# A change to a kernel

A Trainium2 kernel in raw Bass. Each change is traced through the code before it is run; then its result is given, and at the end why.

## The inputs

From the reference program:

~~~python
D_MODEL = 1024
BATCH = 1
SEQ = 256
DEPTH = 2
DEC_BATCH = 8
DEC_SEQ = 1
PAST_LEN = 2048
PAGE_SIZE = 128
N_AB = (DEPTH + 1) // 2
N_C = DEPTH // 2
D_A = D_MODEL // 2
A_GROUPS = 8
CONV_W = 3
HEAD_B = 64
D_B = D_MODEL // 2
H_B = D_B // HEAD_B
R_DECAY = 64
R_AAA = 64
R_GATE = 128
P_B = 3 * D_B + R_DECAY + R_AAA + R_GATE
P_AB = 3 * D_A + P_B
GN_EPS = 64e-5
D_C = D_MODEL
CHUNK = 128
C_GROUPS = 8
C_GROUP_CH = D_C // C_GROUPS
N_EXPERTS = 64
TOP_K = 8
N_GROUPS = 8
TOPK_GROUPS = 4
EXPERTS_PER_GROUP = N_EXPERTS // N_GROUPS
D_EXPERT = 256
D_SHARED = 256
ROUTE_SCALE = 2.5
EPS = 1e-6
kernel_name = 'hybrid_conv_rwkv7_gmlp_moe_adaln_step'
~~~

The reference program's inputs, by name, type and shape:

~~~text
x_prompt: float32 [1, 256, 1024]
x_sample: float32 [8, 1, 1024]
c_prompt: float32 [1, 1024]
c_sample: float32 [8, 1024]
state_conv: float32 [1, 8, 2, 512]
state_shift: float32 [1, 8, 1792]
state_wkv: float32 [1, 8, 8, 64, 64]
w_mod: float32 [2, 1024, 6144]
b_mod: float32 [2, 6144]
norm_g: float32 [2, 4, 1024]
ab_w_in: float32 [1, 1024, 3328]
ab_conv_w: float32 [1, 3, 512]
ab_mu: float32 [1, 1792]
ab_w0: float32 [1, 512]
ab_w_decay_up: float32 [1, 64, 512]
ab_a0: float32 [1, 512]
ab_a_up: float32 [1, 64, 512]
ab_g_up: float32 [1, 128, 512]
ab_k_k: float32 [1, 512]
ab_k_a: float32 [1, 512]
ab_r_k: float32 [1, 8, 64]
ab_gn_g: float32 [1, 512]
ab_gn_b: float32 [1, 512]
ab_w_out: float32 [1, 1024, 1024]
gm_w_in: float32 [1, 1024, 2048]
gm_b_in: float32 [1, 2048]
gm_ln_g: float32 [1, 1024]
gm_ln_b: float32 [1, 1024]
gm_w_s: float32 [1, 8, 128, 128]
gm_b_s: float32 [1, 8, 128]
gm_w_out: float32 [1, 1024, 1024]
moe_w_router: float32 [2, 1024, 64]
moe_b_router: float32 [2, 64]
moe_w_gate: float32 [2, 64, 1024, 256]
moe_w_up: float32 [2, 64, 1024, 256]
moe_w_down: float32 [2, 64, 256, 1024]
moe_ws_gate: float32 [2, 1024, 256]
moe_ws_up: float32 [2, 1024, 256]
moe_ws_down: float32 [2, 256, 1024]
~~~

## The kernel

This version passes the check below. Parts that the changes do not touch are left out, as marked.

~~~python
from contextlib import ExitStack
import numpy as np
import concourse.bass as bass
from concourse import mybir
F32 = mybir.dt.float32
ALU = mybir.AluOpType
ACT = mybir.ActivationFunctionType
AX = mybir.AxisListType
P = 128
D = 1024
DT = D // P
NPR, NSA = 256, 8
T = NPR + NSA
NSEQ = 1 + NSA
DA = DB = 512
H, HD = 8, 64
QT = DB // P
PB = 3 * DB + 256
PBT = PB // P
PROJ = 3 * DA + PB
PROJT = PROJ // P
CH = 64
NCH = NPR // CH
NE, DE = 64, 256
NG, TOPG = 8, 4
TR = T // 3
EPS, GN_EPS = 1e-6, 64e-5
ROUTE_SCALE = 2.5
BIG = 1e30
EMH = float(np.exp(-0.5))
NSMALL = 20
UNIT = 2048
MSLOTS = 5
ESLOTS = 12
ONE = 1
CAP = 64
MAXR = -(-T // CAP)
MOD_FIRST = 4
PROJ_ORDER = [12, 6, 7, 8, 9, 10, 11, 0, 1, 4, 5, 2, 3]
PROJ_TILE = [2 * u + i for u in PROJ_ORDER for i in range(2)]
MOD_PROJ = [[MOD_FIRST + u] for u in range(13)]
MOD_LATE = MOD_FIRST + sum(len(x) for x in MOD_PROJ)
NPAIR = NE // 2
EBODY = 4
NTURN = NPAIR // EBODY
PU = 6
RU = NPAIR * PU
SEL_R = NPAIR + 2
GAT_R = SEL_R // 2 * 16
XT_R = 2 * (NPAIR + 1)
CB_R = DT * (NPAIR + 1)
C_ID, C_ONE, C_BLK, C_UPS, C_UPI, C_LOS, C_LV0T, C_LV, C_S4 = 0, 128, 256, 384, 512, 640, 768, 896, 896 + 6 * 128
C_TRI = C_S4 + NSEQ
C_IOTA = C_TRI + 64
C_TOK = C_IOTA + T
C_UPT = C_TOK + 3
C_UPF = C_UPT + P
NCONST = C_UPF + P
# ... lines 59 to 84 left out
def build(nc, ins, outs):
# ... lines 86 to 91 left out
    vec_scratch = nc.dram_tensor("vec_scratch", (NSA, 6, DB), F32).ap()
    out_scratch = nc.dram_tensor("out_scratch", (NSA * H, HD), F32).ap()
    with ExitStack() as ctx:
        def sb(name, shape):
            return ctx.enter_context(nc.sbuf_tensor(name, shape, F32))
        def sem(name):
            return ctx.enter_context(nc.semaphore(name))
# ... lines 99 to 102 left out
        K = sb("K", [P, NCONST])
# ... lines 104 to 114 left out
        psum = ctx.enter_context(nc.psum_tensor("psum", [P, 8, 512], F32))
# ... lines 116 to 123 left out
            def __init__(self, base, size):
                self.base, self.at, self.size = base, 0, size
            def take(self, *shape):
                n = int(np.prod(shape))
                v = self.base[:, self.at:self.at + n]
                self.at += n
                assert self.at <= self.size, self.at
                if len(shape) == 2:
                    v = v.rearrange("p (a b) -> p a b", a=shape[0])
                if len(shape) == 3:
                    v = v.rearrange("p (a b c) -> p a b c", a=shape[0], b=shape[1])
                return v
# ... lines 136 to 150 left out
        PC = side_mem[:, 0:16].rearrange("p (c q) -> p c q", c=NCH)
# ... lines 152 to 166 left out
        XY = flat(26, 34)[:, 0:2048].rearrange("p (m h t) -> p m h t", m=2, h=H)
        X = XY[:, 0]
        Y = (XY[:, 1], flat(52, 56)[:, 0:1024].rearrange("p (h t) -> p h t", h=H))
        Z = flat(34, 38)[:, 0:1024].rearrange("p (h t) -> p h t", h=H)
# ... lines 171 to 187 left out
        ACT_NORMS, DVE_NORMS = (2, 4, 6), (0, 1, 3, 5, 7)
        def squares(k):
            return arena[:, 12 * T:20 * T].rearrange("p (c t) -> p c t", c=DT) if k == 1 else hT
# ... lines 191 to 224 left out
        S = {}
        def signals(*names):
            for n in names:
                S[n] = sem(n)
# ... lines 229 to 247 left out
        h_rows = [nc.dram_tensor(f"h_rows{l}", (T, D), F32).ap() for l in range(2)]
        nrounds = ctx.enter_context(nc.sbuf_tensor("nrounds", [P, 2], mybir.dt.int32))
        rounds = sb("rounds", [P, 2])
        slot_idx = ctx.enter_context(nc.sbuf_tensor("slot_idx", [P, 4], mybir.dt.uint32))
        so_tok = s_tmp[0:NSA].rearrange("p i j -> p (i j)")[:, 0:DB]
        def gram_bank(g):
            return g % 4 if g < 4 or 10 <= g < 14 else 4 + g % 2 if g < 10 else 4 + g % 4
# ... lines 255 to 261 left out
        def half_units(k):
            for u in (2 * k, 2 * k + 1):
                mod_unit.append(len(mix_units))
                mix_units.append(("mod", wm[u // 24, :, :, u % 24 * 256:(u % 24 + 1) * 256], DT))
# ... lines 266 to 274 left out
        U_ABO = len(mix_units)
# ... lines 276 to 278 left out
        def shared_units(l):
            mix_units.append(("shg", moe_ws_gate[l].rearrange("(p c) f -> p c f", c=DT), DT))
            mix_units.append(("shu", moe_ws_up[l].rearrange("(p c) f -> p c f", c=DT), DT))
            mix_units.append(("shd", moe_ws_down[l].rearrange("(p j) n -> p j n", j=2), 2))
# ... lines 283 to 292 left out
        U_GMI, U_GMO = N0, N0 + 8
        U_SH = (N0 - 3, N1 - 3)
        def mix_view(n):
            kind, src, a = mix_units[n]
            return ring[:, n % MSLOTS, :].rearrange("p (a n) -> p a n", a=a)
        def eslot(j):
            return (j + PU) % ESLOTS
        block = ctx.enter_context(nc.Block())
        @block.sync
        def _(sp):
            def load(dst, src, s):
                sp.dma_start(dst, src).then_inc(S[s], 16)
# ... lines 305 to 308 left out
            def wait_used(n):
                kind, l = mix_units[n][0], int(n >= N0)
                if kind == "mod":
                    sp.wait_ge(S["mod_mm"], mod_unit.index(n) + 1)
                elif kind == "proj":
                    sp.wait_ge(S["proj_mm"], 2 * (proj_unit.index(n) + 1))
                elif kind == "gmi":
                    sp.wait_ge(S["z_mm1"], 2 * (n - U_GMI + 1))
                elif kind in ("abo", "gmo"):
                    sp.wait_ge(S["out_mm"], 8 * (l + 1))
                elif kind in ("shg", "shu"):
                    sp.wait_ge(S["sh_mm"], 2 * l + (1 if kind == "shg" else 2))
                else:
                    sp.wait_ge(S["shd_mm"], 8 * (l + 1))
            def mix_load(n):
                if n >= MSLOTS:
                    wait_used(n - MSLOTS)
                sp.dma_start(mix_view(n), mix_units[n][1]).then_inc(mload[n % MSLOTS], 16)
# ... lines 327 to 341 left out
            def expert_load(l, pair2, j):
                sp.dma_start(ring[:, eslot(j), :], expert_src(l, pair2 + (j // PU * 2 + j % 2), j % PU // 2)).then_inc(eload[eslot(j)], 16)
            def experts(l, last):
# ... lines 345 to 359 left out
                if l == 0:
                    sp.wait_ge(S["unit_used"], end * RU + ONE)
            def expert_src(l, e, kind):
                w = (moe_w_gate, moe_w_up, moe_w_down)[kind]
                src = w[l, e] if isinstance(e, int) else w[l, bass.ds(e, 1)].rearrange("o a b -> (o a) b")
                return src.rearrange("(p c) n -> p (c n)", p=P)
            def free_slots(l):
                for j in range(PU):
                    expert_load(l, 0, j)
                expert_load(l, 0, PU + MSLOTS)
# ... lines 370 to 383 left out
            def load(dst, src, s):
                pool.dma_start(dst, src).then_inc(S[s], 16)
# ... lines 386 to 433 left out
            def step(i):
                n[0] += 1
                i.then_inc(S["pool_step"], 1)
                pool.wait_ge(S["pool_step"], n[0])
# ... lines 438 to 441 left out
            def row_sums(out):
                for n in (32, 16, 8, 4, 2):
                    step(nc.gpsimd.tensor_tensor(t[:, :, 0:n], t[:, :, 0:n], t[:, :, n:2 * n], ALU.add))
                step(nc.gpsimd.tensor_tensor(out, t[:, :, 0], t[:, :, 1], ALU.add))
# ... lines 446 to 473 left out
                def gather(jj, count):
                    pool.wait_ge(S["idx"], count)
                    pool.sem_inc(S["gather_go"], 1)
                    pool.indirect_dma_start(xg[jj % 2].rearrange("p c d -> p (c d)"), None, h_rows[l],
                                            bass.IndirectOffsetOnAxis(slot_idx[:, jj:jj + 1], 0)).then_inc(S["gat_" + "ab"[jj % 2]], 16)
                def first_pairs(r):
                    for j in range(2):
                        if not isinstance(r, int):
                            pool.wait_ge(S["xt_mm"], r * XT_R)
                        gather(j, r * SEL_R + (j + 1))
# ... lines 484 to 508 left out
        def _(pe):
            def mm(out, lhsT, rhs, start=True, stop=True):
                return nc.tensor.matmul(out, lhsT, rhs, start=start, stop=stop)
            def tr(out, in_):
                return nc.tensor.transpose(out, in_, ident[0:in_.shape[0], 0:in_.shape[0]])
            def arrived(n):
                pe.wait_ge(mload[n % MSLOTS], 16 * (n // MSLOTS + 1))
            def sum_squares(k):
                for c in range(DT):
                    if k in ACT_NORMS:
                        pe.wait_ge(S["sq_act"], DT * ACT_NORMS.index(k) + c + 1)
                    else:
                        pe.wait_ge(S["sq_ready"], DT * DVE_NORMS.index(k) + c + 1)
                    last = mm(psum[:, 7, 0:T], ones, squares(k)[:, c, :], c == 0, c == DT - 1)
                last.then_inc(S["ss_mm"], 1)
# ... lines 524 to 528 left out
            def mod_turn(g):
                pe.wait_ge(S["mod_row"], 2 * (g + 1))
                if g >= 1:
                    pe.wait_ge(S["mod_set"], g)
                for c in range(DT):
                    last = mm(psum[:, 7, c * NSEQ:(c + 1) * NSEQ], mrow[:, c::DT], K[:, C_S4:C_S4 + NSEQ])
                last.then_inc(S["mod_tr"], 1)
            def mod_half(k):
                if k >= 1:
                    pe.wait_ge(S["mod_row"], k)
                if k % 2 == 0 and k not in (0, MOD_FIRST):
                    mod_turn(k // 2 - 1)
                for u in (2 * k, 2 * k + 1):
# ... lines 542 to 651 left out
            def side(a, h, t):
                return a[:, h if a.shape[1] == H else h // 2, t * P:(t + 1) * P]
            def gram_products(t, m):
                for hh in range(2):
                    g = t * 10 + m * 2 + hh
                    if 6 <= g < 10:
                        pe.wait_ge(S["gram_sb"], g - 1)
                    elif g >= 18:
                        pe.wait_ge(S["gram_sb"], g - 3)
                    for h in range(4 * hh, 4 * hh + 4):
                        last = mm(psum[:, gram_bank(g), (h % 4) * P:(h % 4 + 1) * P], side(pairs[m][0], h, t), side(pairs[m][1], h, t))
                    last.then_inc(S["gram_mm"], 1)
            def level_z(t, k):
                for hh in range(2):
                    n = t * 10 + (k - 1) * 2 + hh
                    if n >= 2:
                        pe.wait_ge(S["xy"], n - 1)
                    for h in range(4 * hh, 4 * hh + 4):
                        last = mm(psum[:, 2 * hh, (h % 4) * P:(h % 4 + 1) * P], L1[:, h, :], Y[t][:, h, :])
                    last.then_inc(S["z_mm"], 1)
            def level_d(t, k):
                for hh in range(2):
                    pe.wait_ge(S["z_sb"], t * 10 + (k - 1) * 2 + hh + 1)
                    for h in range(4 * hh, 4 * hh + 4):
                        last = mm(psum[:, 2 * hh, (h % 4) * P:(h % 4 + 1) * P], X[:, h, :], Z[:, h, :])
                    for h in range(4 * hh, 4 * hh + 4):
                        if k == 5:
                            break
                        last = mm(psum[:, 2 * hh + 1, (h % 4) * P:(h % 4 + 1) * P], Z[:, h, :], X[:, h, :])
                    last.then_inc(S["d_mm"], 1)
            def chunk_rhs(c):
                t, p0, par = c // 2, 64 * (c % 2), c % 2
                if c >= 1:
                    pe.wait_ge(S["s_sb"], c)
                for h in range(H):
                    o = psum[p0:p0 + 64, 6, h * 64:(h + 1) * 64]
                    if c >= 1:
                        mm(o, Az[:, h, c * CH:(c + 1) * CH], S0T[:, h // 2, :], True, False)
                    last = mm(o, L2T[:, h, p0:p0 + 64], Vz[:, par, t, h * 64:(h + 1) * 64], c == 0, True)
                last.then_inc(S["rhs_mm"], 1)
            def chunk_u(c):
                pe.wait_ge(S["rhs_sb"], c + 1)
                p0 = 64 * (c % 2)
                for h in range(H):
                    last = mm(psum[p0:p0 + 64, 7, h * 64:(h + 1) * 64], Y[c // 2][:, h, p0:p0 + 64], rhs_s[:, h * 64:(h + 1) * 64])
                last.then_inc(S["u_mm"], 1)
# ... lines 698 to 742 left out
            chunk_rhs(1)
            level_z(1, 3)
            chunk_u(1)
            level_d(1, 3)
            chunk_out(1)
            level_z(1, 4)
            pe.wait_ge(S["s_sb"], 2)
            gram_products(1, 2)
            level_d(1, 4)
            gram_products(1, 3)
            level_z(1, 5)
            gram_products(1, 4)
            level_d(1, 5)
            pe.wait_ge(S["gram_sb"], 20)
            pe.wait_ge(S["xy"], 20)
            for c in (2, 3):
                chunk_rhs(c)
                chunk_u(c)
                chunk_out(c)
            pe.wait_ge(S["s_sb"], NCH)
            for q in range(QT):
                last = tr(psum[0:64, 0, q * P:(q + 1) * P], S0T[:, q, :])
            last.then_inc(S["wkv_tr"], 1)
            pe.wait_ge(S["samp_in"], 16)
            for q in range(QT):
                last = tr(psum[:, 1, q * NSA:(q + 1) * NSA], so_tok[:, q * P:(q + 1) * P])
            last.then_inc(S["samp_tr"], 1)
            pe.wait_ge(S["wkv_sb"], 1)
            pe.wait_ge(S["samp_sb"], 1)
            for q in range(QT):
                last = mm(psum[:, q, 0:T], blk, outT[:, q, :])
            last.then_inc(S["gn_mm"], 1)
            arrived(U_ABO)
            arrived(U_ABO + 1)
            def mixer_a_part(tiles):
                for m in tiles:
                    for q in range(QT):
                        mm(psum[:, 4 + m, 0:T], mix_view(U_ABO + q // 2)[:, q % 2, m::DT], y_a[:, q, :], q == 0, False)
            mixer_a_part((0, 1))
            pe.wait_ge(S["gn_c"], 1)
            for q in range(QT):
                last = mm(psum[:, q, 0:T], blk, tmp[:, q, :])
            last.then_inc(S["gn_mm"], 1)
            mixer_a_part((2, 3))
            def output_product(l, u0, rhs):
                for u in range(4):
                    arrived(u0 + u)
                def add(m, sources):
                    for q in sources:
                        if l == 1 and m == 0:
                            pe.wait_ge(S["sg_ready"], q + 1)
                        last = mm(psum[:, (m + 4) % 8, 0:T], mix_view(u0 + q // 2)[:, q % 2, m::DT], rhs[:, q, :], q == 0, q == 7)
                    return last
                if l == 0:
                    pe.wait_ge(S["yab_ready"], 1)
                    for m in range(4):
                        add(m, (4, 5))
                    pe.wait_ge(S["yab_ready"], 2)
                for m in range(DT):
                    add(m, (6, 7) if l == 0 and m < 4 else range(8)).then_inc(S["out_mm"], 1)
            def moe(l):
                pe.wait_ge(S["h_ready"], 2 * l + 2)
                pe.wait_ge(S["h_act"], 2 * l + 1)
                for t in range(3):
                    for c in range(DT):
                        last = mm(psum[0:TR, 0, t * NE:(t + 1) * NE], hT[:, c, t * TR:(t + 1) * TR], router[:, l, c, :], c == 0, c == DT - 1)
                last.then_inc(S["logit_mm"], 1)
                for n in range(6):
                    if n >= 2:
                        pe.wait_ge(S["htr_sb"], 6 * l + n - 1)
                    for c in range(4):
                        last = tr(psum[0:TR, 2 + n % 2, c * P:(c + 1) * P], hT[:, (n % 2) * 4 + c, (n // 2) * TR:(n // 2 + 1) * TR])
                    last.then_inc(S["htr_mm"], 1)
                u0 = U_SH[l]
                def shared_in(b, n):
                    arrived(n)
                    for j in range(2):
                        for c in range(DT):
                            last = mm(psum[:, b + j, 0:T], mix_view(n)[:, c, j::2], hT[:, c, :], c == 0, c == DT - 1)
                    last.then_inc(S["sh_mm"], 1)
                shared_in(4, u0)
                pe.wait_ge(S["mask_ready"], l + 1)
                earlier = K[0:TR, C_UPT:C_UPT + TR]
                for t in range(3):
                    for s in range(t + 1):
                        last = mm(psum[0:TR, 1, t * NE:(t + 1) * NE], earlier if s == t else ones[0:TR, 0:TR],
                                  mask[0:TR, s, :], s == 0, s == t)
                for s in range(3):
                    last = mm(psum[0:TR, 1, 3 * NE:4 * NE], ones[0:TR, 0:TR], mask[0:TR, s, :], s == 0, s == 2)
                last.then_inc(S["rank_mm"], 1)
                shared_in(6, u0 + 1)
                pe.wait_ge(S["round_set"], l + 1)
                first = pe.value_load(nrounds[0:1, 0:1], min_val=1, max_val=MAXR) if l else 0
                end = pe.value_load(nrounds[0:1, l:l + 1], min_val=1, max_val=(l + 1) * MAXR)
                def slots(r, j):
                    pe.wait_ge(S["sel"], r * SEL_R + (j + 1))
                    for t in range(3):
                        mm(psum[:, 4, 0:1], slotsel[0:TR, t].rearrange("p a s -> p (a s)"), K[0:TR, C_TOK + t:C_TOK + t + 1], t == 0, t == 2)
                    for t in range(3):
                        last = mm(psum[:, 4, 2:4], slotsel[0:TR, t].rearrange("p a s -> p (a s)"), comb[0:TR, t, 2 * j:2 * j + 2], t == 0, t == 2)
                    last.then_inc(S["slot_mm"], 1)
                pe.wait_ge(S["sh_act"], l + 1)
                slots(first, 0)
                pe.wait_ge(S["htr_sb"], 6 * l + 6)
                pe.wait_ge(S["sh_hid"], l + 1)
                arrived(u0 + 2)
                for m in range(DT):
                    if m >= 2:
                        pe.wait_ge(S["shd_sb"], 8 * l + m - 1)
                    for j in range(2):
                        last = mm(psum[:, 2 + m % 2, 0:T], mix_view(u0 + 2)[:, j, m::DT], shid[:, j, :], j == 0, j == 1)
                    last.then_inc(S["shd_mm"], 1)
                    if m == 2:
                        slots(first, 1)
                pe.wait_ge(S["shd_sb"], 8 * l + 8)
                with pe.Fori(first, end) as r:
                    pe.wait_ge(S["gat_a"], r * GAT_R + 16)
                    pe.wait_ge(S["ht_sb"], r * NPAIR + ONE)
                    for half in range(2):
                        if half:
                            pe.wait_ge(S["xt_sb"], r * XT_R + 1)
                        for c in range(4):
                            last = tr(psum[:, 5, c * P:(c + 1) * P], xg[0][:, half * 4 + c, :])
                        last.then_inc(S["xt_mm"], 1)
                    with pe.Fori(0, NTURN) as i:
                        for b in range(EBODY):
                            done1 = r * NPAIR + i * EBODY + (b + 1)
                            nb = (b + 1) % 2
                            pe.wait_ge(S["gat_" + "ab"[nb]], r * GAT_R + i * 32 + 16 * ((b + 1) // 2 + 1))
                            pe.wait_ge(S["ht_sb"], done1 - 1 + ONE)
                            pe.wait_ge(S["xt_sb"], r * XT_R + i * 8 + (2 * b + 2))
                            for c in range(4):
                                last = tr(psum[:, 5, c * P:(c + 1) * P], xg[nb][:, c, :])
                            last.then_inc(S["xt_mm"], 1)
                            s0 = eslot((b % 2) * PU)
                            def put_back(c):
                                if b or c >= 2:
                                    pe.wait_ge(S["cb_add"], r * CB_R + i * 32 + (8 * b + c) - 1 + ONE)
                                else:
                                    pe.wait_ge(S["cb_add"], r * CB_R + i * 32 + ONE)
                                mm(psum[:, 6 + c % 2, 0:T], gout[:, c::DT], selT[(b + 3) % 4]).then_inc(S["cb_mm"], 1)
                            def product(kind, bank, inp):
                                for e in range(2):
                                    pe.wait_ge(eload[s0 + 2 * kind + e], r * (RU // ESLOTS * 16) + i * 32 + 16 * (b // 2 + 1))
                                for c in range(DT):
                                    for e in range(2):
                                        x = mm(psum[64 * e:64 * e + 64, bank, 0:DE], inp[:, c, 64 * e:64 * e + 64],
                                               ring[:, s0 + 2 * kind + e, c * DE:(c + 1) * DE], c == 0, c == DT - 1)
                                        if c == DT - 1:
                                            x.then_inc(S["unit_used"], 1)
                                    if kind == 1 and c in (1, 3, 5):
                                        put_back(c // 2)
                            pe.wait_ge(S["gsil"], done1 - 1 + ONE)
                            product(0, 0, xgT[b % 2])
                            pe.wait_ge(S["sel"], r * SEL_R + i * EBODY + (b + 3))
                            for t in range(3):
                                mm(psum[:, 4, 0:1], slotsel[0:TR, t].rearrange("p a s -> p (a s)"), K[0:TR, C_TOK + t:C_TOK + t + 1], t == 0, t == 2)
                            for t in range(3):
                                last = mm(psum[:, 4, 2:4], slotsel[0:TR, t].rearrange("p a s -> p (a s)"),
                                          comb[0:TR, t, bass.ds(i * 8 + (2 * b + 4), 2)], t == 0, t == 2)
                            last.then_inc(S["slot_mm"], 1)
                            pe.wait_ge(S["xt_sb"], r * XT_R + i * 8 + (2 * b + 3))
                            for c in range(4):
                                last = tr(psum[:, 5, c * P:(c + 1) * P], xg[nb][:, 4 + c, :])
                            last.then_inc(S["xt_mm"], 1)
                            pe.wait_ge(S["ghid"], done1 - 1 + ONE)
                            pe.wait_ge(S["os_a"], done1 - 1 + ONE)
                            pe.wait_ge(S["os_b"], done1 - 1 + ONE)
                            product(1, 1, xgT[b % 2])
                            for c in (3, 4, 5):
                                put_back(c)
                            pe.wait_ge(S["ghid"], done1 + ONE)
                            pe.wait_ge(S["xt_sb"], r * XT_R + i * 8 + (2 * b + 4))
                            for j in range(2):
                                last = tr(psum[:, 5, j * P:(j + 1) * P], ghid[:, j::2])
                            last.then_inc(S["ht_mm"], 1)
                            for c in (6, 7):
                                put_back(c)
                            pe.wait_ge(S["ht_sb"], done1 + ONE)
                            for e in range(2):
                                pe.wait_ge(eload[s0 + 4 + e], r * (RU // ESLOTS * 16) + i * 32 + 16 * (b // 2 + 1))
                            for n in range(2):
                                for j in range(2):
                                    for e in range(2):
                                        x = mm(psum[64 * e:64 * e + 64, 2 + n, :], ghT[:, j, 64 * e:64 * e + 64],
                                               ring[:, s0 + 4 + e, j * D + n * 512:j * D + n * 512 + 512], j == 0, j == 1)
                                        if n == 1 and j == 1:
                                            x.then_inc(S["unit_used"], 1)
                    pe.wait_ge(S["gat_b"], (r + 1) * GAT_R)
                    pe.wait_ge(S["os_a"], (r + 1) * NPAIR + ONE)
                    pe.wait_ge(S["os_b"], (r + 1) * NPAIR + ONE)
                    for c in range(DT):
                        pe.wait_ge(S["cb_add"], r * CB_R + (DT * NPAIR + max(c - 1, 0)) + ONE)
                        mm(psum[:, 6 + c % 2, 0:T], gout[:, c::DT], selT[3]).then_inc(S["cb_mm"], 1)
                    with pe.If(r + 1 < end):
                        slots(r + 1, 0)
                        slots(r + 1, 1)
            output_product(0, U_ABO, hT)
            pe.wait_ge(S["out_sb"], 4)
            sum_squares(1)
            sum_squares(2)
            moe(0)
            sum_squares(3)
            sum_squares(4)
            pe.wait_ge(S["h_ready"], 3)
            pe.wait_ge(S["h_act"], 2)
            def beside_u(pos):
                if pos == 2:
                    pe.wait_ge(S["gmisc_in"], 32)
                    for g in range(8):
                        last = tr(psum[:, 4 + g // 4, (g % 4) * P:(g % 4 + 1) * P], wsn[:, g, :])
                    last.then_inc(S["ws_tr"], 1)
                elif pos == 8:
                    pe.wait_ge(S["z_sb1"], 8)
                    for g in range(8):
                        last = mm(psum[:, 6, 0:T], ones, z[:, 8 + g, :], g == 0, g == 7)
                    last.then_inc(S["vmu_mm"], 1)
                elif pos == 10:
                    for g in range(8):
                        pe.wait_ge(S["vc_ready"], g + 1)
                        last = mm(psum[:, 7, 0:T], ones, gt1[:, g, :], g == 0, g == 7)
                    last.then_inc(S["vvar_mm"], 1)
                elif pos == 13:
                    pe.wait_ge(S["v_ready"], 1)
                    pe.wait_ge(S["ws_sb"], 1)
                    for t in range(2):
                        for g in range(8):
                            last = tr(psum[:, 2 + 2 * t + g // 4, (g % 4) * P:(g % 4 + 1) * P], z[:, 8 + g, t * P:(t + 1) * P])
                        last.then_inc(S["vt_tr"], 1)
                    for g in range(8):
                        last = tr(psum[0:NSA, 6 + g // 4, (g % 4) * P:(g % 4 + 1) * P], z[:, 8 + g, NPR:T])
                    last.then_inc(S["vt_tr"], 1)
                elif pos == 14:
                    for t in range(2):
                        pe.wait_ge(S["vt_sb"], t + 1)
                        for g in range(8):
                            last = mm(psum[:, 2 + 2 * t + g // 4, (g % 4) * P:(g % 4 + 1) * P], vtok[:, t, g * P:(g + 1) * P], wsT[:, g, :])
                        last.then_inc(S["sg_mm"], 1)
            for pos in range(16):
                n = U_GMI + pos // 2
                if pos % 2 == 0:
                    arrived(n)
                if pos >= 2:
                    pe.wait_ge(S["z_sb1"], pos - 1)
                for c in range(DT):
                    last = mm(psum[:, pos % 2, 0:T], mix_view(n)[:, c, (pos % 2) * P:(pos % 2 + 1) * P], hT[:, c, :], c == 0, c == DT - 1)
                last.then_inc(S["z_mm1"], 1)
                beside_u(pos)
            pe.wait_ge(S["vs_sb"], 1)
            output_product(1, U_GMO, z)
            pe.wait_ge(S["out_sb"], 12)
            sum_squares(5)
            sum_squares(6)
            moe(1)
            sum_squares(7)
            for n in range(6):
                half, t = n // 3, n % 3
                pe.wait_ge(S["y_done"], 3 * DT + 4 * (half + 1))
                if n >= 2:
                    pe.wait_ge(S["fin_sb"], n - 1)
                for c in range(4):
                    last = tr(psum[0:TR, n % 2, c * P:(c + 1) * P], xT[:, half * 4 + c, t * TR:(t + 1) * TR])
                last.then_inc(S["fin_tr"], 1)
        @block.scalar
        def _(act):
            def f(out, in_, func, **kw):
                return nc.scalar.activation(out, in_, func, **kw)
            def root(k):
                act.wait_ge(S["ss_mm"], k + 1)
                f(rstd[:, :], psum[:, 7, 0:T], ACT.Sqrt, bias=eps[:, 0:1]).then_inc(S["sd_ready"], 1)
            def pre(k):
                for c in range(DT):
                    act.wait_ge(S["y_done"], DT * (k // 2 - 1) + c + 1)
                    f(hT[:, c, :], xT[:, c, :], ACT.Square, scale=D ** -0.5).then_inc(S["sq_act"], 1)
                root(k)
                sh, sc = mod[:, k // 4, 3 * (k // 2 % 2)], mod[:, k // 4, 3 * (k // 2 % 2) + 1]
                act.wait_ge(S["norm_half"], k // 2)
                for c in range(4):
                    last = f(hT[:, c, 0:NPR], hT[:, c, 0:NPR], ACT.Identity, bias=sh[:, c, 0:1], scale=sc[:, c, 0:1])
                last.then_inc(S["h_act"], 1)
            act.wait_ge(S["c_in"], 32)
            f(ctok2[0:NSEQ, :], ctok[0:NSEQ, :], ACT.Silu).then_inc(S["silu_c"], 1)
            def mod_rows(k):
                act.wait_ge(S["mod_mm"], 2 * (k + 1))
                if k >= 2:
                    act.wait_ge(S["mod_tr"], k // 2)
                f(mrow[:, k % 2 * 512:(k % 2 + 1) * 512], psum[:, 6, :], ACT.Copy).then_inc(S["mod_row"], 1)
            mod_rows(0)
            mod_rows(1)
            root(0)
            mod_rows(2)
            mod_rows(3)
            def beside_projection(pos):
                if pos == 15:
                    act.wait_ge(S["small_in"], 16 * NSMALL)
                    act.wait_ge(S["mixed"], 1)
                    f(xm[0:64, 12, :], xm[0:64, 12, :], ACT.Tanh).then_inc(S["lora_in"], 1)
                    f(xm[:, 13, :], xm[:, 13, :], ACT.Sigmoid).then_inc(S["lora_in"], 1)
                elif pos == 16:
                    act.wait_ge(S["lora_mm"], 1)
                    for q in range(QT):
                        last = f(ld[:, q, :], psum[:, 2 + q, 0:T], ACT.Sigmoid, bias=w0[:, q:q + 1])
                    last.then_inc(S["lora_sb"], 1)
                elif pos == 17:
                    act.wait_ge(S["lora_mm"], 2)
                    for q in range(QT):
                        last = f(a_sig[:, q, :], psum[:, 2 + q, 0:T], ACT.Sigmoid, bias=a0[:, q:q + 1])
                    last.then_inc(S["lora_sb"], 1)
                elif pos == 18:
                    act.wait_ge(S["lora_mm"], 3)
                    f(g_t, psum[:, 2:6, 0:T], ACT.Copy).then_inc(S["lora_sb"], 1)
                elif pos == 20:
                    act.wait_ge(S["kkss_mm"], 1)
                    f(tmp, psum[:, 2:6, 0:T], ACT.Sqrt).then_inc(S["kknorm"], 1)
                elif pos == 21:
                    act.wait_ge(S["cs_ready"], 1)
                    f(px, px, ACT.Exp).then_inc(S["exp_step"], 1)
                    f(ld, cs, ACT.Exp, scale=-1.0).then_inc(S["exp_step"], 1)
                    act.wait_ge(S["exp_step"], 2)
                    f(cs, cs, ACT.Exp).then_inc(S["exp_ready"], 1)
            for pos in range(PROJT):
                m = PROJ_TILE[pos]
                if m == 0:
                    act.wait_ge(S["st_sb"], 2)
                    act.wait_ge(S["conv_out"], 16)
                act.wait_ge(S["proj_mm"], pos + 1)
                f(conv_in[:, m, :] if m < 12 else proj[:, m, :], psum[:, pos % 2, 0:T], ACT.Copy).then_inc(S["proj_sb"], 1)
# ... lines 1070 to 1090 left out
            def outputs(l, y):
                for m in range(DT):
                    act.wait_ge(S["out_mm"], 8 * l + m + 1)
                    f(y[:, m, :], psum[:, (m + 4) % 8, 0:T], ACT.Copy).then_inc(S["out_sb"], 1)
# ... lines 1095 to 1170 left out
        def _(dve):
            V = nc.vector
            done = [0]
            def v(i):
                done[0] += 1
                i.then_inc(S["vec"], 1)
                dve.wait_ge(S["vec"], done[0])
            def over(col, n):
                return col.unsqueeze(len(col.shape)).broadcast_to([*col.shape, n])
            def inverse_root(k):
                dve.wait_ge(S["ss_mm"], k + 1)
                dve.wait_ge(S["sd_ready"], k + 1)
                v(V.reciprocal(rstd[:, :], rstd[:, :]))
            def rms(k, src, tile_ready=None):
                for c in range(DT):
                    if tile_ready:
                        dve.wait_ge(S[tile_ready[0]], tile_ready[1] + c + 1)
                    V.scalar_tensor_tensor(squares(k)[:, c, :], src[:, c, :], 1.0 / D, src[:, c, :], ALU.mult, ALU.mult).then_inc(S["sq_ready"], 1)
                inverse_root(k)
            wide = lambda n=DT: rstd[:, :].unsqueeze(1).broadcast_to([P, n, T])
            def shift_samples(l, half):
                sh, sc = mod[:, l, 3 * half], mod[:, l, 3 * half + 1]
                v(V.tensor_tensor(hT[:, :, NPR:T], hT[:, :, NPR:T], sc[:, :, 1:NSEQ], ALU.mult))
                V.tensor_tensor(hT[:, :, NPR:T], hT[:, :, NPR:T], sh[:, :, 1:NSEQ], ALU.add)
            def shift_prompt(l, half, tiles):
                sh, sc = mod[:, l, 3 * half], mod[:, l, 3 * half + 1]
                for c in tiles:
                    last = V.tensor_scalar(hT[:, c, 0:NPR], hT[:, c, 0:NPR], sc[:, c, 0:1], sh[:, c, 0:1], ALU.mult, ALU.add)
                last.then_inc(S["h_ready"], 1)
            def pre(k, l, half):
                inverse_root(k)
                V.tensor_tensor(hT[:, 0:4, :], xT[:, 0:4, :], wide(4), ALU.mult).then_inc(S["norm_half"], 1)
                v(V.tensor_tensor(hT[:, 4:8, :], xT[:, 4:8, :], wide(4), ALU.mult))
                dve.wait_ge(S["norm_half"], k // 2)
                shift_samples(l, half)
                shift_prompt(l, half, range(4, DT))
            def post(k, l, half, y, tile_ready=None):
                rms(k, y, tile_ready)
                v(V.tensor_tensor(y, y, wide(), ALU.mult))
                g = mod[:, l, 3 * half + 2]
                v(V.tensor_tensor(y[:, :, NPR:T], y[:, :, NPR:T], g[:, :, 1:NSEQ], ALU.mult))
                V.tensor_tensor(xT[:, :, NPR:T], xT[:, :, NPR:T], y[:, :, NPR:T], ALU.add)
                for c in range(DT):
                    V.scalar_tensor_tensor(xT[:, c, 0:NPR], y[:, c, 0:NPR], g[:, c, 0:1], xT[:, c, 0:NPR], ALU.mult, ALU.add).then_inc(S["y_done"], 1)
                dve.wait_ge(S["y_done"], DT * (2 * l + half + 1))
# ... lines 1216 to 1331 left out
            def wide4(col):
                return K[:, col:col + P].unsqueeze(1).broadcast_to([P, 4, P])
            quad = lambda b: psum[:, b, :].rearrange("p (h t) -> p h t", h=4)
            gram = ((L1, C_LOS), None, (L2T, C_UPS), (R1T, C_UPI), (R2T, C_UPI))
            def gram_masks(t, m):
                dst, mask_ = gram[m]
                for hh in range(2):
                    g = t * 10 + m * 2 + hh
                    dve.wait_ge(S["gram_mm"], g + 1)
                    V.tensor_tensor(dst[:, 4 * hh:4 * hh + 4, :], quad(gram_bank(g)), wide4(mask_), ALU.mult).then_inc(S["gram_sb"], 1)
# ... lines 1342 to 1355 left out
            def level_z(t, k):
                for hh in range(2):
                    hs = slice(4 * hh, 4 * hh + 4)
                    dve.wait_ge(S["z_mm"], t * 10 + (k - 1) * 2 + hh + 1)
                    V.tensor_tensor(Z[:, hs], quad(2 * hh), wide4(C_LV + k * P), ALU.mult).then_inc(S["z_sb"], 1)
            def level_xy(t, k):
                for hh in range(2):
                    hs = slice(4 * hh, 4 * hh + 4)
                    n = t * 10 + (k - 1) * 2 + hh
                    dve.wait_ge(S["d_mm"], n + 1)
                    last = V.tensor_tensor(Y[t][:, hs], Y[t][:, hs], quad(2 * hh), ALU.subtract)
                    if k < 5:
                        last = V.tensor_tensor(X[:, hs], X[:, hs], quad(2 * hh + 1), ALU.subtract)
                    last.then_inc(S["xy"], 1)
                    dve.wait_ge(S["xy"], n + 1)
            def chunk_rhs(c):
                ps = slice(64 * (c % 2), 64 * (c % 2) + 64)
                dve.wait_ge(S["rhs_mm"], c + 1)
                V.tensor_copy(rhs_s[ps, :], psum[ps, 6, :]).then_inc(S["rhs_sb"], 1)
            def chunk_u(c):
                ps = slice(64 * (c % 2), 64 * (c % 2) + 64)
                dve.wait_ge(S["u_mm"], c + 1)
                V.tensor_scalar(Uz[ps, c % 2, :], psum[ps, 7, :], -1.0, None, ALU.mult).then_inc(S["u_sb"], 1)
# ... lines 1379 to 1383 left out
                if c == 0:
                    v(V.tensor_copy(S0T, s_ps))
                else:
                    v(V.tensor_tensor(S0T, S0T, s_ps, ALU.add))
                V.tensor_tensor(S0T, S0T, over(PC[:, c, :], HD), ALU.mult).then_inc(S["s_sb"], 1)
                dve.wait_ge(S["s_sb"], c + 1)
            dve.wait_ge(S["svec_out"], 64)
            gram_masks(0, 0)
            start_inverse(0)
            mod_part(9)
            for k in range(1, 6):
                level_z(0, k)
                if k <= 3:
                    gram_masks(0, k + 1)
                level_xy(0, k)
                if k == 4:
                    mod_part(10)
            gram_masks(1, 0)
            start_inverse(1)
            mod_part(11)
            level_z(1, 1)
            chunk_rhs(0)
            level_xy(1, 1)
            chunk_u(0)
            level_z(1, 2)
            chunk_out(0)
            level_xy(1, 2)
            chunk_rhs(1)
            level_z(1, 3)
            chunk_u(1)
            level_xy(1, 3)
            chunk_out(1)
            level_z(1, 4)
            gram_masks(1, 2)
            level_xy(1, 4)
            gram_masks(1, 3)
            level_z(1, 5)
            gram_masks(1, 4)
            level_xy(1, 5)
            for c in (2, 3):
                chunk_rhs(c)
                chunk_u(c)
                if c == 2:
                    for q in range(QT):
                        last = V.scalar_tensor_tensor(bonus[:, q], bonus[:, q], gn_b[:, q:q + 1], g_t[:, q], ALU.add, ALU.mult)
                    v(last)
                    v(V.tensor_tensor(g_t, g_t, over(gn_g, T), ALU.mult))
                chunk_out(c)
            dve.wait_ge(S["samp_tr"], 1)
            V.tensor_copy(outT[:, :, NPR:T], psum[:, 1, 0:QT * NSA].rearrange("p (q s) -> p q s", q=QT)).then_inc(S["samp_sb"], 1)
            dve.wait_ge(S["samp_sb"], 1)
            dve.wait_ge(S["o_sb"], NCH)
            dve.wait_ge(S["gn_mm"], 1)
            v(V.scalar_tensor_tensor(outT, psum[:, 0:4, 0:T], -1.0 / HD, outT, ALU.mult, ALU.add))
            V.scalar_tensor_tensor(tmp, outT, 1.0 / HD, outT, ALU.mult, ALU.mult).then_inc(S["gn_c"], 1)
            v(V.tensor_tensor(outT, outT, g_t, ALU.mult))
            dve.wait_ge(S["gn_mm"], 2)
            dve.wait_ge(S["gn_sd"], 1)
            for q in (slice(0, 2), slice(2, 4)):
                v(V.reciprocal(tmp[:, q], tmp[:, q]))
                v(V.tensor_tensor(outT[:, q], outT[:, q], tmp[:, q], ALU.mult))
                V.tensor_tensor(outT[:, q], outT[:, q], bonus[:, q], ALU.add).then_inc(S["yab_ready"], 1)
            def moe(l):
                if l == 0:
                    dve.wait_ge(S["rwkv_free"], 1)
                g3 = lambda a: a[0:TR]
                dve.wait_ge(S["score_ready"], l + 1)
                v(V.tensor_tensor(g3(sel), g3(score), brout[:, l].unsqueeze(1).broadcast_to([TR, 3, NE]), ALU.add))
                for t in range(3):
                    for g in range(NG):
                        last = V.max(out=gt8[0:TR, t, g, :], in_=sel[0:TR, t, g * 8:(g + 1) * 8])
                v(last)
                v(V.tensor_tensor(g3(grp), gt8[0:TR, :, :, 0], gt8[0:TR, :, :, 1], ALU.add))
                for t in range(3):
                    a = grp[0:TR, t].unsqueeze(1).broadcast_to([TR, NG, NG])
                    b = grp[0:TR, t].unsqueeze(2).broadcast_to([TR, NG, NG])
                    c1, c2 = (c[0:TR, t].rearrange("p (g h) -> p g h", g=NG) for c in (cmp1, cmp2))
                    V.tensor_tensor(c1, a, b, ALU.is_gt)
                    v(V.tensor_tensor(c2, a, b, ALU.is_equal))
                v(V.tensor_tensor(g3(cmp2), g3(cmp2), K[0:TR, C_TRI:C_TRI + 64].unsqueeze(1).broadcast_to([TR, 3, 64]), ALU.mult))
                v(V.tensor_tensor(g3(cmp1), g3(cmp1), g3(cmp2), ALU.add))
                v(V.tensor_reduce(g3(rank), g3(cmp1).rearrange("p t (g h) -> p t g h", g=NG), AX.X, ALU.add))
                v(V.tensor_scalar(g3(gm), g3(rank), float(TOPG), None, ALU.is_lt))
                eg = lambda a: a[0:TR].rearrange("p t (g e) -> p t g e", g=NG)
                v(V.tensor_tensor(eg(selm), eg(sel), over(g3(gm), 8), ALU.mult))
                v(V.tensor_scalar(g3(gm), g3(gm), -1.0, BIG, ALU.add, ALU.mult))
                v(V.tensor_tensor(eg(selm), eg(selm), over(g3(gm), 8), ALU.add))
                for t in range(3):
                    v(V.max(out=top8[0:TR, t, :], in_=selm[0:TR, t, :]))
                    v(V.match_replace(out=rep[0:TR, t, :], in_to_replace=top8[0:TR, t, :], in_values=selm[0:TR, t, :], imm_value=-2 * BIG))
                V.tensor_tensor(g3(mask), g3(rep), g3(selm), ALU.is_lt).then_inc(S["mask_ready"], 1)
                dve.wait_ge(S["mask_ready"], l + 1)
                v(V.tensor_tensor(g3(score), g3(score), g3(mask), ALU.mult))
                v(V.tensor_reduce(csum[0:TR], g3(score), AX.X, ALU.add))
                v(V.reciprocal(csum[0:TR], csum[0:TR]))
                v(V.tensor_scalar(csum[0:TR], csum[0:TR], ROUTE_SCALE, None, ALU.mult))
                V.memset(comb[0:TR, :, NE:NE + 4], 0.0)
                V.memset(posm[0:TR, :, NE:NE + 4], -1.0)
                v(V.tensor_tensor(comb[0:TR, :, 0:NE], g3(score), over(csum[0:TR], NE), ALU.mult))
                dve.wait_ge(S["rank_mm"], l + 1)
                pm = posm[0:TR, :, 0:NE]
                v(V.scalar_tensor_tensor(pm, psum[0:TR, 1, 0:3 * NE].rearrange("p (t e) -> p t e", t=3), 1.0, g3(mask), ALU.add, ALU.mult))
                v(V.tensor_scalar(pm, pm, -1.0, None, ALU.add))
                v(V.tensor_reduce(cmax[0:TR], psum[0:TR, 1, 3 * NE:4 * NE], AX.X, ALU.max))
                for n in range(1, MAXR):
                    v(V.tensor_scalar(cthr[0:TR, n - 1:n], cmax[0:TR], float(CAP * n), None, ALU.is_gt))
                v(V.tensor_reduce(cmax[0:TR], cthr[0:TR, 0:MAXR - 1], AX.X, ALU.add))
                v(V.tensor_scalar(rounds[0:TR, l:l + 1], cmax[0:TR], 1.0, None, ALU.add))
                if l:
                    v(V.tensor_tensor(rounds[0:TR, 1:2], rounds[0:TR, 0:1], rounds[0:TR, 1:2], ALU.add))
                V.memset(gout, 0.0)
                V.memset(selT[3], 0.0)
                V.tensor_copy(nrounds[0:TR, l:l + 1], rounds[0:TR, l:l + 1]).then_inc(S["round_set"], 1)
                dve.wait_ge(S["round_set"], l + 1)
                first = dve.value_load(nrounds[0:1, 0:1], min_val=1, max_val=MAXR) if l else 0
                end = dve.value_load(nrounds[0:1, l:l + 1], min_val=1, max_val=(l + 1) * MAXR)
                def choose(j2):
                    iota = K[0:TR, C_IOTA:C_IOTA + CAP].unsqueeze(1).broadcast_to([TR, 2, CAP])
                    for t in range(3):
                        p = posm[0:TR, t, bass.ds(j2, 2)] if not isinstance(j2, int) else posm[0:TR, t, j2:j2 + 2]
                        last = V.tensor_tensor(slotsel[0:TR, t], iota, over(p, CAP), ALU.is_equal)
                    last.then_inc(S["sel"], 1)
                def take_slots(jj, count):
                    dve.wait_ge(S["slot_mm"], count)
                    V.tensor_copy(idxf[:, jj:jj + 1], psum[:, 4, 0:1])
                    V.tensor_copy(wt[0:64, jj:jj + 1], psum[0:64, 4, 2:3])
                    V.tensor_copy(wt[64:128, jj:jj + 1], psum[64:128, 4, 3:4]).then_inc(S["idxf"], 1)
                    dve.wait_ge(S["idxf"], count)
                    V.tensor_copy(slot_idx[:, jj:jj + 1], idxf[:, jj:jj + 1])
                    V.tensor_scalar(selT[jj], K[:, C_IOTA:C_IOTA + T], idxf[:, jj:jj + 1], None, ALU.is_equal).then_inc(S["idx"], 1)
                def add_back(base, tiles=range(DT)):
                    for c in tiles:
                        dve.wait_ge(S["cb_mm"], base + (c + 1))
                        V.tensor_tensor(yacc[:, c, :], yacc[:, c, :], psum[:, 6 + c % 2, 0:T], ALU.add).then_inc(S["cb_add"], 1)
                choose(0)
                dve.wait_ge(S["sh_act"], l + 1)
                dve.wait_ge(S["sh_mm"], 2 * l + 2)
                V.tensor_tensor(shid, ssil, psum[:, 6:8, 0:T], ALU.mult).then_inc(S["sh_hid"], 1)
                take_slots(0, first * SEL_R + 1)
                choose(2)
                take_slots(1, first * SEL_R + 2)
                dve.wait_ge(S["shd_sb"], 8 * l + 8)
                with dve.Fori(first, end) as r:
                    with dve.Fori(0, NTURN) as i:
                        for b in range(EBODY):
                            done1 = r * NPAIR + i * EBODY + (b + 1)
                            used0 = r * RU + i * (EBODY * PU) + b * PU
                            choose(i * 8 + (2 * b + 4))
                            take_slots((b + 2) % 4, r * SEL_R + i * EBODY + (b + 3))
                            dve.wait_ge(S["cb_add"], r * CB_R + i * 32 + 8 * b + ONE)
                            add_back(r * CB_R + i * 32 + 8 * b, range(3))
                            dve.wait_ge(S["gsil"], done1 + ONE)
                            dve.wait_ge(S["unit_used"], used0 + 4 + ONE)
                            dve.wait_ge(S["ht_mm"], done1 - 1 + ONE)
                            V.scalar_tensor_tensor(ghid, gsil, wt[:, b:b + 1], psum[:, 1, 0:DE], ALU.mult, ALU.mult).then_inc(S["ghid"], 1)
                            add_back(r * CB_R + i * 32 + 8 * b, range(3, DT))
                            dve.wait_ge(S["unit_used"], used0 + 6 + ONE)
                            V.tensor_copy(gout[:, 512:D], psum[:, 3, :]).then_inc(S["os_b"], 1)
                    dve.wait_ge(S["cb_add"], r * CB_R + DT * NPAIR + ONE)
                    add_back(r * CB_R + DT * NPAIR)
                    dve.wait_ge(S["cb_add"], r * CB_R + CB_R + ONE)
                    V.memset(selT[3], 0.0)
                    V.tensor_scalar(posm[0:TR, :, :], posm[0:TR, :, :], -float(CAP), None, ALU.add).then_inc(S["next"], 1)
                    with dve.If(r + 1 < end):
                        dve.wait_ge(S["next"], r + 1)
                        for j in range(2):
                            choose(2 * j)
                            take_slots(j, (r + 1) * SEL_R + (j + 1))
            post(1, 0, 0, yacc, ("out_sb", 0))
            pre(2, 0, 1)
            moe(0)
            post(3, 0, 1, yacc)
            pre(4, 1, 0)
            vz, uz = z[:, 8:16, :], z[:, 0:8, :]
            dve.wait_ge(S["ws_tr"], 1)
            V.tensor_tensor(wsT.rearrange("p (a g) n -> p a g n", a=2), psum[:, 4:6, :].rearrange("p a (g n) -> p a g n", g=4),
                            upi_full.unsqueeze(1).unsqueeze(1).broadcast_to([P, 2, 4, P]), ALU.mult).then_inc(S["ws_sb"], 1)
            dve.wait_ge(S["z_sb1"], 8)
            dve.wait_ge(S["vmu_mm"], 1)
            v(V.tensor_scalar(mu_b, psum[:, 6, 0:T], 1.0 / D, None, ALU.mult))
            v(V.tensor_tensor(vz, vz, mu_b.unsqueeze(1).broadcast_to([P, 8, T]), ALU.subtract))
            for g in range(DT):
                V.scalar_tensor_tensor(gt1[:, g], vz[:, g], 1.0 / D, vz[:, g], ALU.mult, ALU.mult).then_inc(S["vc_ready"], 1)
            dve.wait_ge(S["vvar_mm"], 1)
            dve.wait_ge(S["ln_sd"], 1)
            v(V.reciprocal(rstd[:, :], rstd[:, :]))
            v(V.tensor_tensor(vz, vz, wide(), ALU.mult))
            for g in range(8):
                last = V.tensor_scalar(vz[:, g], vz[:, g], ln_g[:, g:g + 1], ln_b[:, g:g + 1], ALU.mult, ALU.add)
            last.then_inc(S["v_ready"], 1)
            dve.wait_ge(S["v_ready"], 1)
            dve.wait_ge(S["gmisc_in"], 32)
            for g in range(8):
                last = V.tensor_scalar(gt2[:, g, NPR:T], vz[:, g, NPR:T], ws00[:, g:g + 1], bsb[:, g, 0:1], ALU.mult, ALU.add)
            v(last)
            for t in range(2):
                dve.wait_ge(S["sg_mm"], t + 1)
                for a in range(2):
                    v(V.tensor_tensor(gt2[:, 4 * a:4 * a + 4, t * P:(t + 1) * P],
                                      psum[:, 2 + 2 * t + a, :].rearrange("p (g n) -> p g n", g=4), bsb[:, 4 * a:4 * a + 4, :], ALU.add))
            for g in range(DT):
                dve.wait_ge(S["z_sb1"], 8 + g + 1)
                V.tensor_tensor(uz[:, g], uz[:, g], gt2[:, g], ALU.mult).then_inc(S["sg_ready"], 1)
            post(5, 1, 0, gt1, ("out_sb", 8))
            pre(6, 1, 1)
            moe(1)
            post(7, 1, 1, yacc)
_INS = ['x_prompt', 'x_sample', 'c_prompt', 'c_sample', 'state_conv', 'state_shift', 'state_wkv', 'w_mod', 'b_mod', 'norm_g',
        'ab_w_in', 'ab_conv_w', 'ab_mu', 'ab_w0', 'ab_w_decay_up', 'ab_a0', 'ab_a_up', 'ab_g_up', 'ab_k_k', 'ab_k_a', 'ab_r_k',
        'ab_gn_g', 'ab_gn_b', 'ab_w_out', 'gm_w_in', 'gm_b_in', 'gm_ln_g', 'gm_ln_b', 'gm_w_s', 'gm_b_s', 'gm_w_out',
        'moe_w_router', 'moe_b_router', 'moe_w_gate', 'moe_w_up', 'moe_w_down', 'moe_ws_gate', 'moe_ws_up', 'moe_ws_down']
_OUTS = [(1, NPR, D), (NSA, 1, D), (1, 1, 2, DA), (1, NSA, 2, DA), (1, 1, PB), (1, NSA, PB), (1, 1, H, HD, HD), (1, NSA, H, HD, HD), (1, NSA, 1, D)]
def kernel(**inputs):
    import concourse.bacc as _bacc
    from concourse.bass_utils import run_bass_kernel_spmd as _run
    nc = _bacc.Bacc("TRN2", target_bir_lowering=False, num_devices=1)
    arrays, ins, outs = {}, [], []
    for name in _INS:
        a = np.ascontiguousarray(inputs[name])
        arrays[f"in_{name}"] = a
        ins.append(nc.dram_tensor(f"in_{name}", a.shape, F32, kind="ExternalInput").ap())
    arrays["shape_constants"] = shape_constants()
    ins.append(nc.dram_tensor("shape_constants", (P, NCONST), F32, kind="ExternalInput").ap())
    for i, shape in enumerate(_OUTS):
        outs.append(nc.dram_tensor(f"out_{i}_dram", shape, F32, kind="ExternalOutput").ap())
    build(nc, ins, outs)
    r = _run(nc, [arrays], core_ids=[0])
    return tuple(r.results[0][f"out_{i}_dram"] for i in range(len(_OUTS)))
~~~

## The check

Each version is built for the chip and then run in the instruction-level simulator with its race detector on. The run must end, and the outputs must be finite and agree with the reference within bounds. A version can fail by a data race, a semaphore race, a deadlock, NaN or inf, wrong values, a read of memory that it has not written, or a refusal by the build. The simulator fills memory that was never written with NaN and refuses most reads of bytes that still belong to an earlier tile.

## Change 1, to the kernel above

~~~diff
--- before.py
+++ after.py
@@ -890,8 +890,6 @@
                                                ring[:, s0 + 2 * kind + e, c * DE:(c + 1) * DE], c == 0, c == DT - 1)
                                         if c == DT - 1:
                                             x.then_inc(S["unit_used"], 1)
-                                    if kind == 1 and c in (1, 3, 5):
-                                        put_back(c // 2)
                             pe.wait_ge(S["gsil"], done1 - 1 + ONE)
                             product(0, 0, xgT[b % 2])
                             pe.wait_ge(S["sel"], r * SEL_R + i * EBODY + (b + 3))
@@ -909,14 +907,12 @@
                             pe.wait_ge(S["os_a"], done1 - 1 + ONE)
                             pe.wait_ge(S["os_b"], done1 - 1 + ONE)
                             product(1, 1, xgT[b % 2])
-                            for c in (3, 4, 5):
-                                put_back(c)
                             pe.wait_ge(S["ghid"], done1 + ONE)
                             pe.wait_ge(S["xt_sb"], r * XT_R + i * 8 + (2 * b + 4))
                             for j in range(2):
                                 last = tr(psum[:, 5, j * P:(j + 1) * P], ghid[:, j::2])
                             last.then_inc(S["ht_mm"], 1)
-                            for c in (6, 7):
+                            for c in range(DT):
                                 put_back(c)
                             pe.wait_ge(S["ht_sb"], done1 + ONE)
                             for e in range(2):
~~~

### Trace

1. The diff by hunk.
   - Hunk 1 drops the three `put_back(c // 2)` calls (c = 0, 1, 2) from inside `product(1, 1, ...)`. They touch PSUM banks 6 and 7, `gout`, `selT`, and semaphores `cb_add` (wait) and `cb_mm` (increment).
   - Hunk 2, first part, drops `put_back` for c = 3, 4, 5 between `product(1, ...)` and the wait on `ghid`.
   - Hunk 2, second part, widens the loop after the `ghid` transposes from `(6, 7)` to `range(DT)`. All eight put-backs of a body now follow `last.then_inc(S["ht_mm"], 1)`.

2. Count of `cb_mm`. Before: 3 + 3 + 2 = 8 per body. After: 8 per body, in the same order c = 0..7. The tail loop after the turns adds eight more, so a round gives 8 * 32 + 8 = 264 = `CB_R`. The totals agree; only the position has moved.

3. Operands of the moved matmuls. `mm(psum[:, 6 + c % 2, 0:T], gout[:, c::DT], selT[(b + 3) % 4])` is unchanged. Could `gout` be overwritten before the later read? The DVE half is written by `V.tensor_copy(gout[:, 512:D], psum[:, 3, :])` after `unit_used >= used0 + 6 + ONE`. The last two of those increments come from the down product, which PE still issues after the put-backs, and matmuls complete in program order. That half stays ordered. The scalar engine's writer of the other half is left out in `moe`, so nothing is claimed for it.

4. `selT` slot. In body b, DVE writes `selT[(b + 2) % 4]` through `take_slots`, while put-back reads `selT[(b + 3) % 4]`. For b = 0 these are slots 2 and 3. The next write of slot 3 is at b = 1, behind DVE's `add_back(..., range(3, DT))` of body 0, which needs all eight `cb_mm`. That closes the overwrite question.

5. PE order now, for r = 0, i = 0, b = 0 (`done1` = 1):
   - `product(0, 0, ...)`, two `unit_used` increments; the slot matmuls (`slot_mm` reaches 3); the second xg transposes.
   - `pe.wait_ge(S["ghid"], done1 - 1 + ONE)`, value 1, met before the body's own production by an initial increment.
   - `product(1, 1, ...)`, two more `unit_used` increments and now no `cb_mm`.
   - `pe.wait_ge(S["ghid"], done1 + ONE)`, value 2.
   - only afterwards the transposes of `ghid`, then `put_back(0)`, which would raise `cb_mm` to 1.

6. DVE order for the same body:
   - `choose(4)`, then `take_slots(2, 3)`, which waits for `slot_mm` 3. PE supplies that before its `ghid` wait.
   - `dve.wait_ge(S["cb_add"], 0 + ONE)`, value 1.
   - `add_back(0, range(3))`: its first line is `dve.wait_ge(S["cb_mm"], base + (c + 1))`, value 1 with c = 0, then 2 and 3.
   - only then the waits on `gsil`, `unit_used` and `ht_mm`, and the `scalar_tensor_tensor` into `ghid` with `.then_inc(S["ghid"], 1)`, which raises `ghid` to 2.

7. Do these two waits close a cycle? PE is held at `ghid >= 2`; DVE is held at `cb_mm >= 1`. The printed `cb_mm` increments are those of `put_back` and the tail loop, both on PE after the `ghid` wait. The printed `ghid` increment is on DVE after `add_back(..., range(3))`. Each engine has its own in-order instruction stream, so neither can pass its wait. The cycle stands.

8. Could an unseen initial increment break it? `ghid` thresholds carry `ONE`, which fits one starting increment; a second would let PE transpose `ghid` before body 0 wrote it. `cb_mm` thresholds carry no `ONE`: `base + (c + 1)` counts from zero. The cycle needs `cb_mm` below 3 at this point. In the version before, the three puts inside the product supplied exactly 1, 2 and 3 ahead of the `ghid` wait. Lines of `moe` on the scalar engine are left out, but the printed thresholds leave no room for supplementary counts.

9. Middle body, r = 0, i = 3, b = 2 (`done1` = 15): DVE would need `cb_mm >= 96 + 16 + 1 = 113` before raising `ghid` to 16, and PE would need `ghid >= 16` before its 113th put-back. The last body (`done1` = 32) has the pair 249 and 33. The same cycle exists in each, so the first body already stops.

10. Bank access: `put_back(c)` for c >= 2 waits `cb_add >= base + c`, so DVE has drained the bank's earlier tile before it is rewritten. No bank conflict arises from the move, and it would come after the stop anyway. No space or operand legality changes.

11. Weighing: the circular wait between `pe.wait_ge(S["ghid"], done1 + ONE)` and DVE's `cb_mm` wait in `add_back(..., range(3))` is met on every schedule in the first expert body of layer 0. Nothing in the moved reads fails earlier. The forecast is a hang.

Verdict before the run: it deadlocks (chance of passing: 2 in 100).

### Result

The version deadlocked.

~~~text
DeadlockException: Deadlock detected!
simulate(): machine quiescent with 6 timeline(s) still parked — deadlock:
  Core 0: DVE waits for PE, PE waits for DVE.
  The program has branches, so an instruction said to be still to come may never run.
  Core 0: DVE is stuck at I-6345 (TensorTensor, kernel.py:1513): cb_mm (Sem232) is 0 and must be >= 1. PE I-3143 (Matmult, kernel.py:511) would add 1, but comes 4 instructions after I-3132, where PE is stuck; 79 more instructions would add to it.
  Core 0: PE is stuck at I-3132 (RegisterAlu, just before kernel.py:513): ghid (Sem227) is 1 and must be >= 2. DVE I-6373 (TensorScalarPtr, kernel.py:1534) would add 1, but comes 8 instructions after I-6345, where DVE is stuck; 7 more instructions would add to it.
  Core 0: PL is stuck at I-893 (EventSemaphore, just before kernel.py:477): idx (Sem220) is 3 and must be >= 4. DVE I-6334 (TensorScalarPtr, kernel.py:1509) adds 1 on each pass of its loop, and DVE is stuck in that loop at I-6345; 13 more instructions would add to it.
  Core 0: SP is stuck at I-273 (DMACopy, kernel.py:343): unit_used (Sem234) is 5 and must be >= 6. PE I-3067 (Matmult, kernel.py:511) adds 1 on each pass of its loop, and PE is stuck in that loop at I-3132; 47 more instructions would add to it.
  Core 0: ACT is stuck at I-5221 (EventSemaphore, just before kernel.py:1005): ht_mm (Sem228) is 1 and must be >= 2. PE I-3135 (Matmult, kernel.py:513) would add 1, but comes 2 instructions after I-3132, where PE is stuck; 7 more instructions would add to it.
~~~

## Trying a fix

Steps 5 to 7 found this fault: DVE is held at `cb_mm` 0 of 1, PE at `ghid` 1 of 2. With all eight put-backs kept after the transposes, the repair must raise `ghid` before DVE waits for any put-back of the body. Moving the first three adds behind it keeps all eight put-backs after the transposes.

~~~diff
--- before.py
+++ after.py
@@ -1528,10 +1528,9 @@
                             take_slots((b + 2) % 4, r * SEL_R + i * EBODY + (b + 3))
                             dve.wait_ge(S["cb_add"], r * CB_R + i * 32 + 8 * b + ONE)
-                            add_back(r * CB_R + i * 32 + 8 * b, range(3))
                             dve.wait_ge(S["gsil"], done1 + ONE)
                             dve.wait_ge(S["unit_used"], used0 + 4 + ONE)
                             dve.wait_ge(S["ht_mm"], done1 - 1 + ONE)
                             V.scalar_tensor_tensor(ghid, gsil, wt[:, b:b + 1], psum[:, 1, 0:DE], ALU.mult, ALU.mult).then_inc(S["ghid"], 1)
-                            add_back(r * CB_R + i * 32 + 8 * b, range(3, DT))
+                            add_back(r * CB_R + i * 32 + 8 * b)
                             dve.wait_ge(S["unit_used"], used0 + 6 + ONE)
                             V.tensor_copy(gout[:, 512:D], psum[:, 3, :]).then_inc(S["os_b"], 1)
~~~

DVE now needs only `gsil`, `unit_used` and `ht_mm` before raising `ghid`; PE then transposes and issues put-backs, drained in order c = 0..7. Counts stay eight per body, the `cb_add` wait still separates bodies, and each reused bank waits for its earlier add. `selT` and DVE's half of `gout` are still rewritten only after their reads. The risk is a left-out scalar line that relies on the old interleaving, which seems unlikely, so a pass is expected. Chance of passing: 92 in 100.

The patched version passed the check.

The run confirms that the patched version passes; it was not run on a chip. The patch cures the circular wait and keeps all eight put-backs late. It gives up adding three tiles before the `ghid` write. The forecast's "DVE now needs only `gsil`, `unit_used` and `ht_mm`" is false: `slot_mm`, `idxf` and `cb_add` waits also precede it. The forecast's word on scalar lines was a guess.

## Why change 1 failed

The deciding rule is that a stream cannot pass its own unmet wait, so two streams stop for good when each waits for an increment that the other makes only after its own wait. It follows from the overview page of the Trainium skill: each engine has its own instruction stream and they synchronize only through semaphores. Before the change, `if kind == 1 and c in (1, 3, 5): put_back(c // 2)` protected these lines. The same waits would hang a chip (not run).

The trace in hindsight. The forecast of the trace was right, and steps 5 to 7 decided it. A recount confirms 264 for `CB_R`, the pair 113 and 16 for i = 3, b = 2, and the pair 249 and 33 for the last body. Step 8 rested on inference, because initial increments may lie in left-out lines; the message bears it out, with one starting count on `ghid` and none on `cb_mm`. Step 3 left the scalar engine's writer of the other `gout` half open. The deadlock did not settle that; the patched version, which keeps the late put-backs, passed with the race detector on.

To carry over. When semaphore increments are moved later past a wait on the same engine, find the engine that satisfies that wait and check whether it must first consume one of the moved increments, directly or through the waits of another engine. Matching totals per loop do not exclude a cycle.
